# Up-projection weight sums moved to accumulating DMAs with a new product order, and the down-projection turned into ordinary tiled groups, with pool sizes retuned

A Trainium2 kernel in Tile, reviewed for correctness before it was run.

## The reference

~~~python
import math
import jax, jax.numpy as jnp
from jax import lax
import numpy as np
D_MODEL = 2048
BATCH = 1
SEQ = 512
DEPTH = 1
N_HEADS = 8
HEAD_DIM = 64
V_DIM = 2 * HEAD_DIM
ATTN_WIDTH = N_HEADS * V_DIM
Q_BLOCK = 128
CONV_CH = 1024
CONV_K = 31
D_FF = 5632
FFN_CONV_K = 3
PLE_DIM = 256
EPS = 1e-6
LN_EPS = 1e-5
Q_COLS = N_HEADS * 2 * HEAD_DIM
K_COLS = N_HEADS * 2 * HEAD_DIM
V_COLS = N_HEADS * V_DIM
GLU_COLS = 2 * CONV_CH
GATE_COLS = 2 * D_MODEL
IN_COLS = Q_COLS + K_COLS + V_COLS + GLU_COLS + GATE_COLS
kernel_name = "hybrid_diffattn_conformer_convffn_block"
def _rmsnorm(x, g):
    xf = x.astype(jnp.float32)
    y = xf * lax.rsqrt(jnp.mean(xf * xf, axis=-1, keepdims=True) + EPS)
    return (y * g.astype(jnp.float32)).astype(x.dtype)
def _layernorm(x, g, b):
    xf = x.astype(jnp.float32)
    mu = jnp.mean(xf, axis=-1, keepdims=True)
    var = jnp.mean(jnp.square(xf - mu), axis=-1, keepdims=True)
    y = (xf - mu) * lax.rsqrt(var + LN_EPS)
    return (y * g.astype(jnp.float32) + b.astype(jnp.float32)).astype(x.dtype)
def _causal_dwconv(x, w, b):
    k = w.shape[0]
    c = x.shape[-1]
    y = lax.conv_general_dilated(
        x, w[:, None, :].astype(x.dtype), window_strides=(1,), padding=[(k - 1, 0)],
        dimension_numbers=("NWC", "WIO", "NWC"), feature_group_count=c)
    return y + b.astype(x.dtype)
def _alibi_slopes():
    return jnp.exp2(-8.0 * jnp.arange(1, N_HEADS + 1, dtype=jnp.float32) / N_HEADS)
def _diff_attention(hq, hk, hv, lam, g_subln, lam_init):
    b, s = hq.shape[0], hq.shape[1]
    q = hq.reshape(b, s, N_HEADS, 2, HEAD_DIM).transpose(3, 0, 2, 1, 4)
    k = hk.reshape(b, s, N_HEADS, 2, HEAD_DIM).transpose(3, 0, 2, 1, 4)
    v = hv.reshape(b, s, N_HEADS, V_DIM).transpose(0, 2, 1, 3)
    n_blk = s // Q_BLOCK
    qb = q.reshape(2, b, N_HEADS, n_blk, Q_BLOCK, HEAD_DIM).transpose(3, 0, 1, 2, 4, 5)
    slopes = _alibi_slopes()
    k_pos = jnp.arange(s, dtype=jnp.int32)
    scale = HEAD_DIM ** -0.5
    def block(args):
        qi, i = args
        q_pos = i * Q_BLOCK + jnp.arange(Q_BLOCK, dtype=jnp.int32)
        dist = q_pos[:, None] - k_pos[None, :]
        bias = -slopes[:, None, None] * dist.astype(jnp.float32)[None]
        sc = jnp.einsum("nbhqd,nbhkd->nbhqk", qi, k).astype(jnp.float32) * scale + bias
        sc = jnp.where(dist >= 0, sc, -jnp.inf)
        pr = jax.nn.softmax(sc, axis=-1)
        a = pr[0] - lam * pr[1]
        return jnp.einsum("bhqk,bhke->bhqe", a.astype(v.dtype), v)
    out = lax.map(block, (qb, jnp.arange(n_blk, dtype=jnp.int32)))
    out = out.transpose(1, 0, 3, 2, 4).reshape(b, s, N_HEADS, V_DIM)
    out = _rmsnorm(out, g_subln) * (1.0 - lam_init)
    return out.reshape(b, s, ATTN_WIDTH)
def _conformer_conv(glu_in, conv_w, conv_b, ln_g, ln_b, w_br):
    a, g = jnp.split(glu_in, 2, axis=-1)
    u = a * jax.nn.sigmoid(g)
    u = _causal_dwconv(u, conv_w, conv_b)
    u = _layernorm(u, ln_g, ln_b)
    u = jax.nn.silu(u)
    return u @ w_br
def setup_inputs(seed: int = 0) -> dict:
    key = jax.random.key(seed)
    ks = jax.random.split(key, 26)
    f32 = jnp.float32
    L, D = DEPTH, D_MODEL
    def nrm(k, shape, fan_in):
        return jax.random.normal(k, shape, f32) * (fan_in ** -0.5)
    def gain(k, shape):
        return 1.0 + 0.02 * jax.random.normal(k, shape, f32)
    return {
        "x": jax.random.normal(ks[0], (BATCH, SEQ, D), f32),
        "p": jax.random.normal(ks[1], (DEPTH, BATCH, SEQ, PLE_DIM), f32),
        "g_mix": gain(ks[2], (L, D)),
        "w_in": nrm(ks[3], (L, D, IN_COLS), D),
        "lam_q1": 0.1 * jax.random.normal(ks[4], (L, HEAD_DIM), f32),
        "lam_k1": 0.1 * jax.random.normal(ks[5], (L, HEAD_DIM), f32),
        "lam_q2": 0.1 * jax.random.normal(ks[6], (L, HEAD_DIM), f32),
        "lam_k2": 0.1 * jax.random.normal(ks[7], (L, HEAD_DIM), f32),
        "g_subln": gain(ks[8], (L, V_DIM)),
        "w_attn_br": nrm(ks[9], (L, ATTN_WIDTH, D), ATTN_WIDTH),
        "conv_w": nrm(ks[10], (L, CONV_K, CONV_CH), CONV_K),
        "conv_b": 0.02 * jax.random.normal(ks[11], (L, CONV_CH), f32),
        "ln_g": gain(ks[12], (L, CONV_CH)),
        "ln_b": 0.02 * jax.random.normal(ks[13], (L, CONV_CH), f32),
        "w_conv_br": nrm(ks[14], (L, CONV_CH, D), CONV_CH),
        "w_o": nrm(ks[15], (L, D, D), D),
        "g_ffn": gain(ks[16], (L, D)),
        "w_up": nrm(ks[17], (L, D, 2 * D_FF), D),
        "ffn_conv_w": nrm(ks[18], (L, FFN_CONV_K, 2 * D_FF), FFN_CONV_K),
        "ffn_conv_b": 0.02 * jax.random.normal(ks[19], (L, 2 * D_FF), f32),
        "w_down": nrm(ks[20], (L, D_FF, D), D_FF),
        "g_ple": gain(ks[21], (L, D)),
        "w_ple_gate": nrm(ks[22], (L, D, D), D),
        "w_ple_proj": nrm(ks[23], (L, PLE_DIM, D), PLE_DIM),
        "g_final": gain(ks[24], (D,)),
    }
def reference(x, p, g_mix, w_in, lam_q1, lam_k1, lam_q2, lam_k2, g_subln, w_attn_br,
              conv_w, conv_b, ln_g, ln_b, w_conv_br, w_o, g_ffn, w_up, ffn_conv_w,
              ffn_conv_b, w_down, g_ple, w_ple_gate, w_ple_proj, g_final):
    splits = np.cumsum([Q_COLS, K_COLS, V_COLS, GLU_COLS, D_MODEL]).tolist()
    for l in range(DEPTH):
        lam_init = 0.8 - 0.6 * math.exp(-0.3 * l)
        lam = (jnp.exp(jnp.sum(lam_q1[l].astype(jnp.float32) * lam_k1[l].astype(jnp.float32)))
               - jnp.exp(jnp.sum(lam_q2[l].astype(jnp.float32) * lam_k2[l].astype(jnp.float32)))
               + lam_init)
        h = _rmsnorm(x, g_mix[l])
        z = h @ w_in[l]
        hq, hk, hv, glu_in, gate_a, gate_c = jnp.split(z, splits, axis=-1)
        attn = _diff_attention(hq, hk, hv, lam, g_subln[l], lam_init) @ w_attn_br[l]
        conv = _conformer_conv(glu_in, conv_w[l], conv_b[l], ln_g[l], ln_b[l], w_conv_br[l])
        merged = jax.nn.sigmoid(gate_a) * attn + jax.nn.sigmoid(gate_c) * conv
        x = x + merged @ w_o[l]
        h = _rmsnorm(x, g_ffn[l])
        u = _causal_dwconv(h @ w_up[l], ffn_conv_w[l], ffn_conv_b[l])
        ug, uv = jnp.split(u, 2, axis=-1)
        x = x + (jax.nn.silu(ug) * uv) @ w_down[l]
        h = _rmsnorm(x, g_ple[l])
        x = x + jax.nn.sigmoid(h @ w_ple_gate[l]) * (p[l].astype(x.dtype) @ w_ple_proj[l])
    return _rmsnorm(x, g_final)
_first_inputs = setup_inputs
def setup_inputs(seed=0):
    import zlib
    import numpy as np
    out = dict(_first_inputs(seed))
    spreads = {}
    factors = {'g_mix': 3.568,
     'lam_k1': 4.462,
     'lam_q2': 4.673,
     'g_subln': 6.867,
     'conv_b': 4.679,
     'ln_g': 8.0,
     'ln_b': 8.0,
     'g_ffn': 4.64,
     'ffn_conv_b': 4.599,
     'g_ple': 8.0,
     'g_final': 2.845}
    for name, (base, spread) in spreads.items():
        noise = np.random.default_rng([zlib.crc32(name.encode()), seed]).standard_normal(out[name].shape)
        drawn = base * np.exp(spread * noise) if base else spread * noise
        out[name] = __import__('jax').numpy.asarray(drawn.astype(out[name].dtype))
    for name, factor in factors.items():
        out[name] = (out[name] * factor).astype(out[name].dtype)
    return out
_drawn_inputs = setup_inputs
def setup_inputs(seed=0):
    import zlib
    import numpy as np
    out = dict(_drawn_inputs(seed))
    spreads = {}
    factors = {'g_subln': 26.354,
     'ln_g': 27.602,
     'ln_b': 26.389,
     'g_ple': 200.0,
     'g_final': 23.047,
     'g_ffn': 2.858,
     'ffn_conv_b': 2.811,
     'p': 8.0,
     'w_ple_gate': 8.0,
     'w_ple_proj': 8.0}
    for name, (base, spread) in spreads.items():
        noise = np.random.default_rng([zlib.crc32(name.encode()), seed]).standard_normal(out[name].shape)
        drawn = base * np.exp(spread * noise) if base else spread * noise
        out[name] = __import__('jax').numpy.asarray(drawn.astype(out[name].dtype))
    for name, factor in factors.items():
        out[name] = (out[name] * factor).astype(out[name].dtype)
    return out
~~~

## The kernel before

This version passed the check below.

Parts that the change does not touch are left out, as marked.

~~~python
from contextlib import ExitStack
import numpy as np
import concourse.bacc as bacc
import concourse.bass as bass
import concourse.tile as tile
from concourse import mybir
from concourse.bass_utils import run_bass_kernel_spmd
from concourse.masks import make_identity
F32 = mybir.dt.float32
F32R = mybir.dt.float32r
AF = mybir.ActivationFunctionType
ALU = mybir.AluOpType
AX = mybir.AxisListType
P = 128
S = 512
D = 2048
KD = D // P
NH = 8
CC = 1024
KC = CC // P
CK = 31
DFF = 5632
KF = DFF // P
PLE = 256
EPS = 1e-6
LN_EPS = 1e-5
LAM_INIT = 0.8 - 0.6
AHEAD, LP, LA = 16.0, 2, 4
OUTS = [[2 * g, 2 * g + 1, 2 * g + 8, 2 * g + 9] for g in range(4)]
PARTS = [12, 12, 10, 10]
H = S // 2
LEFT, RIGHT = slice(0, H), slice(H, S)
ORDER = [1, 2, 6, 5, 7, 3, 4]
ALL, TOK_A, TOK_B = slice(0, S), slice(0, 256), slice(256, S)
CB = 6
KEPT = 5
WARM = 8
OUT = [2, 4, 4, 4, 2]
SLOTS = 78
RAWS = 8
C_GFFN, C_GPLE, C_GFIN = 0, 16, 32
C_CW = 48
C_CB = C_CW + KC * CK
C_LG = C_CB + KC
C_LB = C_LG + KC
C_FW = C_LB + KC
C_FB = C_FW + 2 * KF * 3
C_GS = C_FB + 2 * KF
C_LAM = C_GS + 1
NPAR = C_LAM + 256
class Group:
    def __init__(self, w, rhs, evict, tok=False, before=None, ns=ALL, keep=None):
        self.ns = ns
        self.w, self.rhs, self.evict, self.tok, self.before = w, rhs, evict, tok, before
        self.n = w.shape[0]
        self.nm = w.shape[3] // P
        self.keep = keep
class Pair:
    n = 7
    def __init__(self, w, rhs, evict, before=None, after=None):
        self.w, self.rhs, self.evict, self.before, self.after = w, rhs, evict, before, after
        self.kh = w.shape[2]
        self.raw, self.cut, self.ps, self.c = {}, {}, {}, {}
class Kernel:
    def __init__(self, tc, ctx, t):
        self.tc, self.nc, self.t = tc, tc.nc, t
        pool = lambda name, bufs, **k: ctx.enter_context(tc.tile_pool(name=name, bufs=bufs, **k))
        self.const = pool("const", 1)
        self.slots = pool("slots", SLOTS)
        self.wraw = pool("wraw", RAWS)
        self.whi = pool("whi", 3)
        self.wlo = pool("wlo", 3)
        self.small = pool("small", 4)
        self.mm = pool("mm", 5, space=bass.MemoryType.PSUM)
        self.aux = pool("aux", 3, space=bass.MemoryType.PSUM)
        self.dram = pool("dram", 1, space=bass.MemoryType.DRAM)
        self.bg = []
    def A(self, dt=F32):
        return self.slots.tile([P, S], dt, tag="a", name="a")
    def X(self):
        return self.aux.tile([P, S], F32, tag="x", name="x")
    def sm(self, n=4, tag="s"):
        return self.small.tile([P, n], F32, tag=tag + str(n), name="sm")
    def D(self, name):
        return self.dram.tile([P, S], F32, tag=name, name=name)
    def load(self, out, in_):
        self.tc.keep_in_program_order(self.nc.sync.dma_start(out=out, in_=in_))
    def add_bg(self, gen, rate=1):
        self.bg.append((gen, rate))
        return gen
    def pump(self):
        for item in list(self.bg):
            gen, rate = item
            for _ in range(rate):
                try:
                    next(gen)
                except StopIteration:
                    self.bg.remove(item)
                    break
    def drain(self, gen):
        for item in list(self.bg):
            if item[0] is gen:
                for _ in gen:
                    pass
                if item in self.bg:
                    self.bg.remove(item)
    def split(self, src, scale=None):
        nc = self.nc
        hi, lo = self.A(F32R), self.A(F32R)
        if scale is None:
            nc.scalar.activation(hi, src, AF.Copy)
            nc.vector.tensor_tensor(lo, src, hi.bitcast(F32), op=ALU.subtract)
        else:
            nc.scalar.activation(hi, src, AF.Copy, scale=scale)
            nc.vector.scalar_tensor_tensor(lo, src, scale, hi.bitcast(F32), op0=ALU.mult, op1=ALU.subtract)
        return hi, lo
    def operands(self, T, q, b1, b2):
        nc = self.nc
        def put(p, src, sign=1.0):
            t = T[p][q] = self.A(F32R)
            if sign == 1.0:
                nc.scalar.activation(t[:, LEFT], src, AF.Copy)
                nc.vector.tensor_tensor(t[:, RIGHT], src, t.bitcast(F32)[:, LEFT], op=ALU.subtract)
            else:
                nc.scalar.activation(t[:, LEFT], src, AF.Copy, scale=sign)
                nc.vector.scalar_tensor_tensor(t[:, RIGHT], src, sign, t.bitcast(F32)[:, LEFT], op0=ALU.mult, op1=ALU.subtract)
        u, v = self.A(), self.A()
        nc.gpsimd.tensor_tensor(u[:, LEFT], b1[:, LEFT], b1[:, RIGHT], op=ALU.subtract)
        nc.gpsimd.tensor_tensor(v[:, LEFT], u[:, LEFT], b2[:, RIGHT], op=ALU.add)
        nc.gpsimd.tensor_tensor(u[:, RIGHT], b2[:, RIGHT], b1[:, RIGHT], op=ALU.subtract)
        nc.gpsimd.tensor_tensor(v[:, RIGHT], v[:, LEFT], b2[:, LEFT], op=ALU.subtract)
        put(1, b1[:, LEFT])
        yield
        put(2, b2[:, LEFT])
        yield
        put(6, v[:, LEFT], -1.0)
        yield
        put(5, u[:, LEFT])
        yield
        put(7, u[:, RIGHT])
        yield
        put(3, b2[:, RIGHT])
        yield
        put(4, v[:, RIGHT])
        yield
    def ones_times(self, parts):
        ps = self.X()
        for n, x in enumerate(parts):
            ins = self.nc.tensor.matmul(ps, lhsT=self.onesr, rhs=x, start=n == 0, stop=n == 1)
            if n == 0:
                self.tc.keep_in_program_order(ins)
        return ps
    def colsum(self, acc):
        nc = self.nc
        parts = self.split(acc)
        yield from self.rest(2)
        ps, d, ss = self.ones_times(parts), self.A(), self.sm()
        for j in range(4):
            nc.vector.tensor_tensor(d[:, j * P:(j + 1) * P], ps[:, j * P:(j + 1) * P], self.ident, op=ALU.mult)
        nc.vector.tensor_reduce(ss, d.rearrange("p (a b) -> p a b", a=4), axis=AX.X, op=ALU.add)
        return ss
# ... lines 162 to 164 left out
    def colsum_now(self, acc, js):
        nc = self.nc
        ps = self.X()
        for n, j in enumerate(js):
            nc.tensor.matmul(ps[:, n:n + 1], lhsT=acc[:, j * P:(j + 1) * P], rhs=self.ones[:, 0:1], start=True, stop=True)
        return ps[:, 0:len(js)]
    def rsqrt(self, ss, scale, eps, n=4):
        nc = self.nc
        v, r, a, r2 = (self.sm(n) for _ in range(4))
        nc.vector.tensor_scalar(v, ss, scale, eps, op0=ALU.mult, op1=ALU.add)
        nc.gpsimd.tensor_tensor(r, v, self.mhalf[:, :n], op=ALU.pow)
        nc.vector.scalar_tensor_tensor(a, v, -0.5, r, op0=ALU.mult, op1=ALU.mult)
        nc.vector.tensor_tensor(a, a, r, op=ALU.mult)
        nc.vector.scalar_tensor_tensor(r2, a, 1.5, r, op0=ALU.add, op1=ALU.mult)
        return r2
    def diag(self, r, n):
        nc = self.nc
        d = self.A()
        for j in range(n):
            nc.vector.tensor_scalar(d[:, j * P:(j + 1) * P], self.ident, r[:, j:j + 1], None, op0=ALU.mult)
        return d
    def bcast(self, r, n=4):
        parts = self.split(self.diag(r, 4))
        yield from self.rest(n)
        b = self.A()
# ... lines 190 to 195 left out
    def square_add(self, src, acc):
        nc = self.nc
        if acc is None:
            acc = self.A()
            nc.scalar.activation(acc, src, AF.Square)
        else:
            q = self.A()
            nc.scalar.activation(q, src, AF.Square)
            nc.vector.tensor_tensor(acc, acc, q, op=ALU.add)
        return acc
    def run(self, groups):
        nc = self.nc
        chunks = [(g, c) for g in groups for c in range(g.n)]
        raws, preps, tiles = {}, {}, {}
        begun = set()
        work = [g.kh * 0.347 if isinstance(g, Pair) else 1.36 * g.nm for g, _ in chunks]
        def cut(hi, lo, w):
            nc.scalar.activation(hi, w, AF.Copy)
            nc.vector.tensor_tensor(lo, w, hi.bitcast(F32), op=ALU.subtract)
        def dma(i, kks=(slice(0, 2),)):
            if i < len(chunks):
                g, c = chunks[i]
                if isinstance(g, Pair):
                    for h in {0: (0,), 1: (1,), 2: (2, 3)}.get(c, ()):
                        g.raw[h] = self.wraw.tile([P, g.kh, P], F32, tag="w", name="wraw")
                        self.load(out=g.raw[h], in_=g.w[h])
                    return
                if i not in raws:
                    raws[i] = self.wraw.tile([P, 2, S], F32, tag="w", name="wraw")
                for kk in kks:
                    self.load(out=raws[i][:, kk, :g.nm * P], in_=g.w[c][:, kk])
        def loads(i):
            t, j = 0.0, i + 1
            while j < len(chunks) and t < AHEAD and j < i + 7:
                if j not in begun:
                    begun.add(j)
                    dma(j)
                t += work[j]
                j += 1
        def sums(i):
            if i >= len(chunks) or not isinstance(chunks[i][0], Pair):
                return
            g, c = chunks[i]
            add = lambda o, x, y: nc.gpsimd.tensor_tensor(o, x, y, op=ALU.add)
            if c == 2:
                a11, a21, a22 = g.raw[0], g.raw[2], g.raw[3]
                s1 = g.raw[4] = self.wraw.tile([P, g.kh, P], F32, tag="w", name="wraw")
                add(s1, a21, a22)
                add(a21, a21, a11)
                add(a11, a11, s1)
            elif c == 5:
                add(g.raw[1], g.raw[1], g.raw[0])
        def prep(i, kks=(slice(0, 2),)):
            if i >= len(chunks):
                return
            g, c = chunks[i]
            if isinstance(g, Pair):
                hi = self.whi.tile([P, g.kh, P], F32R, tag="w", name="whi")
                lo = self.wlo.tile([P, g.kh, P], F32R, tag="w", name="wlo")
                cut(hi, lo, g.raw[{1: 0, 2: 1, 6: 0, 5: 4, 7: 2, 3: 1, 4: 3}[ORDER[c]]])
                g.cut[c] = hi, lo
                return
            raw = raws[i]
            n = g.nm * P
            if g.keep is not None and c < KEPT:
                preps[i] = [self.A(F32R) for _ in range(2)], [self.A(F32R) for _ in range(2)]
                for hi, lo, w in zip(*preps[i], (raw[:, 0], raw[:, 1])):
                    cut(hi, lo, w)
                return
            if i not in preps:
                tiles[i] = (self.whi.tile([P, 2, S], F32R, tag="w", name="whi"),
                            self.wlo.tile([P, 2, S], F32R, tag="w", name="wlo"))
                preps[i] = [[x[:, kk] for kk in range(2)] for x in tiles[i]]
            hi, lo = tiles[i]
            for kk in kks:
                cut(hi[:, kk, :n], lo[:, kk, :n], raw[:, kk, :n])
        loadx = self.start(dma, prep)
        begun.update(range(3))
        for i, (g, c) in enumerate(chunks):
            for _ in range(2):
                next(loadx, None)
            loads(i)
            prep(i + LP)
            sums(i + LA)
            raws.pop(i, None)
            tiles.pop(i, None)
            if c == 0 and g.before:
                g.before()
            if isinstance(g, Pair):
                self.pair_step(g, c)
                self.pump()
                continue
            if c == 0:
                g.ps = [self.mm.tile([P, S], F32, tag="m", name="m") for _ in range(g.nm)]
            wh, wl = preps.pop(i)
            if g.keep is not None:
                g.keep.append((wh, wl))
            for kk in range(2):
                k = 2 * c + kk
# ... lines 295 to 301 left out
        for m in range(g.nm):
            g.ps[m] = self.mm.tile([P, S], F32, tag="m", name="m")
# ... lines 304 to 307 left out
                    self.pump()
            g.evict(m, g.ps[m])
    def pair_step(self, g, c):
        nc, p = self.nc, ORDER[c]
        name = {1: "b", 6: "b", 7: "b", 4: "b", 2: "a", 5: "c", 3: "c"}[p]
        new = name not in g.ps
        if new:
            g.ps[name] = self.mm.tile([P, S], F32, tag="m", name="m")
        ps = g.ps[name]
        hi, lo = g.cut.pop(c)
        for k in range(g.kh):
            t = g.rhs(p, k)
            nc.tensor.matmul(ps, lhsT=hi[:, k], rhs=t, start=new and k == 0, stop=False, skip_group_check=True)
            nc.tensor.matmul(ps[:, LEFT], lhsT=lo[:, k], rhs=t[:, LEFT], start=False, stop=k == g.kh - 1, skip_group_check=True)
        if p in (1, 6, 5, 4):
            x = g.c[p] = self.A()
            nc.scalar.activation(x, ps, AF.Copy)
        elif p == 2:
            nc.vector.tensor_tensor(g.c[1], ps, g.c[1], op=ALU.add)
        elif p == 7:
            nc.vector.tensor_tensor(g.c[5], ps, g.c[5], op=ALU.add)
        else:
            nc.vector.tensor_tensor(g.c[6], ps, g.c[6], op=ALU.add)
        if p == 4:
            g.evict(g.c[1], g.c[6], g.c[4], g.c[5])
        if g.after:
            g.after(c)
    def products(self, g, m, k, wh, wl, first, last):
        nc = self.nc
        xh, xl = g.rhs(k)
        ms = slice(m * P, (m + 1) * P)
        if g.tok:
            a = ((xh[:, ms], wh), (xh[:, ms], wl), (xl[:, ms], wh))
        else:
            a = ((wh[:, ms], xh[:, g.ns]), (wh[:, ms], xl[:, g.ns]), (wl[:, ms], xh[:, g.ns]))
        out = g.ps[m] if g.tok else g.ps[m][:, :g.ns.stop - g.ns.start]
        for n, (l, r) in enumerate(a):
            nc.tensor.matmul(out, lhsT=l, rhs=r, start=first and n == 0, stop=last and n == 2)
    def start(self, dma, prep):
        nc, t = self.nc, self.t
        gm = self.const.tile([P, KD], F32, name="gm")
        nc.scalar.dma_start(out=gm, in_=t["g_mix"])
        warm = self.const.tile([P, 1], F32, name="warm")
# ... lines 351 to 356 left out
        self.xs, xr = [], []
        def load(k):
            xr.append(self.A())
            self.load(out=xr[k], in_=t["xT"][:, k, :])
            self.xs.append(self.split(xr[k], gm[:, k:k + 1]))
        def rest():
            for k in range(4, KD):
                load(k)
                yield
        for kk in range(2):
            load(kk)
            dma(0, [kk])
            prep(0, [kk])
        for k in range(2, 4):
            load(k)
        for i in range(1, 3):
            dma(i)
            if i < LP:
                prep(i)
        self.ident = self.const.tile([P, P], F32, name="ident")
        make_identity(nc, self.ident)
        self.ones = self.const.tile([P, P], F32, name="ones")
        nc.gpsimd.memset(self.ones, 1.0)
        self.onesr = self.const.tile([P, P], F32R, name="onesr")
        nc.vector.tensor_copy(self.onesr, self.ones)
        self.mhalf = self.const.tile([P, 4], F32, name="mhalf")
        nc.gpsimd.memset(self.mhalf, -0.5)
        self.par = self.const.tile([P, NPAR], F32, name="par")
        def stats():
            acc = None
            for k in range(KD):
                while len(xr) <= k:
                    yield
                if k == 8:
                    self.constants()
                acc = self.square_add(xr[k], acc)
                xr[k] = None
                if k < 6 or k % 2:
                    yield
            ss = yield from self.colsum(acc)
            self.r1 = self.rsqrt(ss, 1.0 / D, EPS)
            self.rb1 = yield from self.bcast(self.r1)
        self.g_stats = self.add_bg(stats())
        return rest()
    def constants(self):
        nc, t = self.nc, self.t
        self.load(out=self.par, in_=t["par"])
        self.dist = self.const.tile([P, S], F32, name="dist")
        nc.gpsimd.iota(self.dist, pattern=[[-1, S]], base=384, channel_multiplier=1, allow_small_or_imprecise_dtypes=True)
        nc.gpsimd.affine_select(out=self.dist, in_=self.dist, pattern=[[-1, S]], compare_op=ALU.is_ge, fill=1e37, base=384, channel_multiplier=1)
        lp, ls = self.const.tile([P, 128], F32, name="lamp"), self.sm(2)
        for c in range(2):
            o = C_LAM + 128 * c
            nc.vector.tensor_tensor(lp[:, 64 * c:64 * c + 64], self.par[:, o:o + 64], self.par[:, o + 64:o + 128], op=ALU.mult)
        nc.vector.tensor_reduce(ls, lp.rearrange("p (a b) -> p a b", a=2), axis=AX.X, op=ALU.add)
        le = self.sm(2)
        nc.scalar.activation(le, ls, AF.Exp)
        self.nlam = self.const.tile([P, 1], F32, name="nlam")
        nc.vector.tensor_tensor(self.nlam, le[:, 1:2], le[:, 0:1], op=ALU.subtract)
        nc.vector.tensor_scalar(self.nlam, self.nlam, -LAM_INIT, None, op0=ALU.add)
        self.gsub = self.const.tile([P, 1], F32, name="gsub")
        nc.vector.tensor_scalar(self.gsub, self.col(C_GS), 1.0 - LAM_INIT, None, op0=ALU.mult)
    def col(self, c):
        return self.par[:, c:c + 1]
    def attention(self):
# ... lines 422 to 424 left out
        def scores(h, i):
            q, (kh, kl) = self.q[h], self.k[h]
            w = (i + 1) * P
            if i == 0:
# ... lines 429 to 431 left out
            bias = live[h][0]
            nm, sums, rc = self.sm(2, "nm"), self.sm(2, "su"), self.sm(2, "rc")
            es = []
            for c in range(2):
                s = self.X()
                n = max(w, 256)
                nc.tensor.matmul(s[:, :n], lhsT=q[c][:, i * P:(i + 1) * P], rhs=kh[c][:, :n], start=True, stop=False)
                nc.tensor.matmul(s[:, :n], lhsT=q[c][:, i * P:(i + 1) * P], rhs=kl[c][:, :n], start=False, stop=True)
                e = self.A()
                nc.vector.tensor_tensor_reduce(out=e[:, :w], in0=s[:, :w], in1=bias[:, 384 - i * P:S], scale=-0.125, scalar=3.0e38,
                                               op0=ALU.add, op1=ALU.min, accum_out=nm[:, c:c + 1])
                nc.scalar.activation(e[:, :w], e[:, :w], AF.Exp, scale=-1.0, bias=nm[:, c:c + 1], accum_out=sums[:, c:c + 1])
                es.append(e)
            nc.vector.reciprocal(rc, sums)
# ... lines 446 to 457 left out
        def values(h, i):
# ... lines 459 to 466 left out
            sq = self.small.tile([P, P], F32, tag="sq", name="sq")
# ... lines 468 to 547 left out
    def build(self):
# ... lines 549 to 553 left out
        rhs_x = lambda k: self.xs[k]
        def ev_v(half):
            def f(ps):
                vs = [self.A() for _ in ps]
# ... lines 558 to 564 left out
        def scale_v(vs, src):
            for tb in range(4):
                nc.vector.tensor_scalar(vs[tb], src[tb], self.r1[:, tb:tb + 1], None, op0=ALU.mult)
        def scaled(ps, rb):
            a = self.A()
            nc.vector.tensor_tensor(a, ps, rb, op=ALU.mult)
# ... lines 571 to 634 left out
        def ev_conv(mg):
            def chain(zs):
                for m, z in zs:
                    nc.vector.tensor_tensor(z, z, ga.pop(m), op=ALU.add)
# ... lines 639 to 675 left out
        def ev_res(mg):
            def chain():
                h = {}
                for m in OUTS[mg]:
# ... lines 680 to 682 left out
                    x1d[m] = self.D(f"x1d{m}")
                    self.load(out=x1d[m], in_=xr[m])
                    yield
                for q in OUTS[mg][:2]:
                    ops = self.operands(T2, q, h[q], h[q + 8])
                    if mg < 2:
                        yield from ops
                    else:
                        later.append(ops)
            def f(ps):
                for m, p in zip(OUTS[mg], ps):
                    nc.vector.tensor_tensor(xr[m], p, xr[m], op=ALU.add)
                self.chain(chain())
            return f
        def scales():
# ... lines 698 to 708 left out
        for mg in range(4):
            groups.append(Group(t["w_o"][mg], lambda k: ms[k], ev_res(mg), before=load_res(mg)))
        ps_, pjd = [], {}
        def load_p():
            for k in range(2):
                a = self.A()
                self.load(out=a, in_=t["pT"][:, k, :])
                ps_.append(self.split(a))
        def ev_proj(mg):
            def f(ps):
                if mg == 0:
                    self.finish_chains()
                    self.chain(scales())
                for m in range(4):
                    z = self.A()
                    if m % 2:
                        nc.scalar.activation(z, ps[m], AF.Copy)
                    else:
                        nc.vector.tensor_copy(z, ps[m])
                    pjd[4 * mg + m] = self.D(f"pjd{4 * mg + m}")
                    self.load(out=pjd[4 * mg + m], in_=z)
                for ops in later:
                    next(ops, None)
                    next(ops, None)
            return f
        for mg in range(4):
            groups.append(Group(t["w_proj"][mg], lambda k: ps_[k], ev_proj(mg)))
        hid = {}
        def fold(c, eng):
            eng.tensor_tensor(c[:, LEFT], c[:, LEFT], c[:, RIGHT], op=ALU.add)
        def first_up():
            for ops in later:
                for _ in ops:
                    pass
        def ev_up(j):
            def chain(c11, c12, c21, c22):
                ys = []
                for l, r, rb, ch in ((c11, c12, self.rb2, j), (c21, c22, self.nrb2, KF + j)):
                    u, y = self.A(), self.A()
                    nc.vector.tensor_tensor(u[:, LEFT], l[:, LEFT], l[:, RIGHT], op=ALU.add)
                    nc.vector.tensor_tensor(u[:, RIGHT], r[:, LEFT], r[:, RIGHT], op=ALU.add)
                    nc.gpsimd.tensor_tensor(u, u, rb, op=ALU.mult)
                    yield
                    w = C_FW + 3 * ch
                    nc.scalar.activation(y, u, AF.Identity, scale=self.col(w + 2), bias=self.col(C_FB + ch))
                    for s in (1, 2):
                        nc.vector.scalar_tensor_tensor(y[:, s:], u[:, :S - s], self.col(w + 2 - s), y[:, s:], op0=ALU.mult, op1=ALU.add)
                    ys.append(y)
                    yield
                yg, yv = ys
                nc.scalar.activation(yg, yg, AF.Silu)
                nc.vector.tensor_tensor(yg, yg, yv, op=ALU.mult)
                hid[j] = self.D(f"hid{j}")
                self.load(out=hid[j], in_=yg)
                yield
            def f(*c):
                self.finish_chains()
                self.chain(chain(*c))
            return f
        Tp = [{p: {} for p in ORDER} for _ in PARTS]
        F0 = [sum(PARTS[:i]) for i in range(len(PARTS))]
        builders = [None] * len(PARTS)
        def builder(pi):
            n = PARTS[pi] // 2
            b = {}
            def fetch(q):
                if q < n:
                    for f in (F0[pi] + q, F0[pi] + n + q):
                        b[f] = self.A()
                        self.load(out=b[f], in_=hid[f])
            fetch(0)
            yield
            for q in range(n):
                fetch(q + 1)
                for _ in self.operands(Tp[pi], q, b[F0[pi] + q], b[F0[pi] + n + q]):
                    pass
                yield
        def begin(pi):
            def f():
                builders[pi] = builder(pi)
                next(builders[pi], None)
                next(builders[pi], None)
            return f
        def build(pi):
            def f(c):
                if c < 6:
                    next(builders[pi], None)
            return f
        def ready(pi, mg):
            def f():
                if mg == 0:
                    for _ in builders[pi]:
                        pass
                if pi == 0:
                    for m in (2 * mg, 2 * mg + 1):
                        self.x1[m] = self.A()
                        self.load(out=self.x1[m], in_=x1d[m])
                if pi + 1 < len(PARTS) and mg == 7:
                    begin(pi + 1)()
            return f
        for j in range(KF):
            last = j == KF - 1
            groups.append(Pair(t["w_up"][j], lambda p, k: T2[p][k], ev_up(j),
                               before=first_up if j == 0 else begin(0) if last else None,
                               after=build(0) if last else None))
        def ev_down(pi, mg):
            def chain(c11, c12, c21, c22):
                for c in (c11, c12, c21, c22):
                    fold(c, nc.vector)
                yield
                for m, l, r, op in ((2 * mg, c11, c12, ALU.add), (2 * mg + 1, c21, c22, ALU.subtract)):
                    x = self.x1[m]
                    for half, c in ((LEFT, l), (RIGHT, r)):
                        nc.gpsimd.tensor_tensor(x[:, half], x[:, half], c[:, LEFT], op=op)
                    yield
            def f(*c):
                self.finish_chains()
                self.chain(chain(*c))
            return f
        for pi, n in enumerate(PARTS):
            for mg in range(8):
                last = pi + 1 < len(PARTS) and mg == 7
                groups.append(Pair(t[f"w_down{pi}"][mg], lambda p, k, pi=pi: Tp[pi][p][k], ev_down(pi, mg),
                                   before=ready(pi, mg), after=build(pi + 1) if last else None))
        h2, pj = {}, {}
        def split_x1():
            for k in range(KD):
                if k == KD - 2:
                    self.finish_chains()
                h2[k] = self.split(self.x1[k], self.col(C_GPLE + k))
                self.nacc = self.square_add(self.x1[k], self.nacc)
                if k % 2:
                    yield
            yield from stats("rb3")()
        def begin_gate():
            self.g_split = self.add_bg(split_x1())
            next(self.g_split)
            next(self.g_split)
        def load_pj(mg):
            def f():
                if mg == 0:
                    begin_gate()
                for m in range(4 * mg, 4 * mg + 4):
                    pj[m] = self.A()
                    self.load(out=pj[m], in_=pjd[m])
            return f
        def ev_gate2(m0, ns=ALL):
            def chain(zs):
                for m, z in zs:
                    z = z[:, ns]
                    x = self.x1[m][:, ns]
                    nc.scalar.activation(z, z, AF.Sigmoid)
                    nc.vector.tensor_tensor(z, z, pj[m][:, ns], op=ALU.mult)
                    nc.vector.tensor_tensor(z, z, x, op=ALU.add)
                    if m == 0:
                        self.nacc = self.A()
                        nc.scalar.activation(self.nacc, z, AF.Square)
                    else:
                        q = self.A()[:, ns]
                        nc.scalar.activation(q, z, AF.Square)
                        nc.vector.tensor_tensor(self.nacc[:, ns], self.nacc[:, ns], q, op=ALU.add)
                    nc.scalar.activation(x, z, AF.Copy, scale=self.col(C_GFIN + m))
                    yield
                if m == KD - 1:
                    yield from final(ns)
            def f(ps):
                if m0 == 0:
                    self.drain(self.g_split)
                zs = []
                for m, p in enumerate(ps):
                    z = self.A()
                    nc.vector.tensor_tensor(z[:, ns], p[:, :ns.stop - ns.start], self.rb3[:, ns], op=ALU.mult)
                    zs.append((m0 + m, z))
                self.chain(chain(zs))
            return f
        def final(ns):
            js = range(ns.start // P, ns.stop // P)
            n = ns.stop - ns.start
            r = self.rsqrt(self.colsum_now(self.nacc, js), 1.0 / D, EPS, len(js))
            rb = self.bcast_now(r, len(js))
            yield
            m = 0
            for w in OUT:
                o = self.wraw.tile([P, 4, 256], F32, tag="w", name="o")
                for x in range(w):
                    nc.vector.tensor_tensor(o[:, x], rb[:, :n], self.x1[m + x][:, ns], op=ALU.mult)
                nc.sync.dma_start(out=t["out"][m:m + w, :, ns].rearrange("m p n -> p m n"), in_=o[:, :w])
                m += w
                yield
        kept = []
        for mg in range(4):
            groups.append(Group(t["w_gate"][mg], lambda k: h2[k], ev_gate2(4 * mg, TOK_A if mg == 3 else ALL),
                                ns=TOK_A if mg == 3 else ALL, keep=kept if mg == 3 else None, before=load_pj(mg)))
        self.again = Group(t["w_gate"][3], lambda k: h2[k], lambda m, ps: ev_gate2(12 + m, TOK_B)([ps]), ns=TOK_B, keep=kept)
        self.again.ps = {}
        self.g_attn = self.add_bg(self.attention())
        self.g_conv = self.add_bg(self.conv(), 3)
        self.run(groups)
        self.finish_chains()
    def chain(self, gen):
        self.chains.append(self.add_bg(gen, 2))
    def finish_chains(self):
        for c in self.chains:
            self.drain(c)
        self.chains = []
def _chunks(w):
    k, m = w.shape
    return np.ascontiguousarray(w.reshape(k // 256, 2, P, m // S, S).transpose(3, 0, 2, 1, 4))
def _cols(v):
    return v.reshape(-1, v.shape[-1] // P, P).transpose(2, 1, 0).reshape(P, -1)
def kernel(x, p, g_mix, w_in, lam_q1, lam_k1, lam_q2, lam_k2, g_subln, w_attn_br, conv_w, conv_b, ln_g, ln_b, w_conv_br,
           w_o, g_ffn, w_up, ffn_conv_w, ffn_conv_b, w_down, g_ple, w_ple_gate, w_ple_proj, g_final):
    wi = w_in[0]
    q, k, v, glu, gates = wi[:, :1024], wi[:, 1024:2048], wi[:, 2048:3072], wi[:, 3072:5120], wi[:, 5120:]
    cols = []
    for kind, a in (("v", 0), ("qk", 0), ("qk", 2), ("v", 512), ("qk", 4), ("qk", 6)):
        if kind == "v":
            cols.append(v[:, a:a + 512])
        else:
            cols += [q[:, a * P:(a + 2) * P], k[:, a * P:(a + 2) * P]]
    for i in range(4):
        cols += [glu[:, 256 * i:256 * i + 256], glu[:, 1024 + 256 * i:1024 + 256 * i + 256]]
    cols.append(gates)
    o_cols = np.concatenate([np.arange(P * m, P * m + P) for g in OUTS for m in g])
    up = w_up[0].reshape(2, KD // 2, P, 2, KF, P).transpose(4, 3, 0, 2, 1, 5).reshape(KF, 4, P, KD // 2, P)
    down, f0 = {}, 0
    for pi, n in enumerate(PARTS):
        w = w_down[0][f0 * P:(f0 + n) * P].reshape(2, n // 2, P, KD // 2, 2, P)
        down[f"w_down{pi}"] = w.transpose(3, 4, 0, 2, 1, 5).reshape(KD // 2, 4, P, n // 2, P)
        f0 += n
    lam = np.concatenate([lam_q1[0], lam_k1[0], lam_q2[0], lam_k2[0]])
    par = np.concatenate([_cols(g_ffn[0]), _cols(g_ple[0]), _cols(g_final), _cols(conv_w[0]), _cols(conv_b[0]),
                          _cols(ln_g[0]), _cols(ln_b[0]), _cols(ffn_conv_w[0]), _cols(ffn_conv_b[0]), _cols(g_subln[0]),
                          np.broadcast_to(lam, (P, 256))], axis=1)
    arrays = {
        "xT": x[0].T.reshape(KD, P, S).transpose(1, 0, 2),
        "pT": p[0, 0].T.reshape(PLE // P, P, S).transpose(1, 0, 2),
        "g_mix": _cols(g_mix[0]),
        "par": par,
        "w_in": _chunks(np.concatenate(cols, axis=1)),
        "w_attn": _chunks(w_attn_br[0]),
        "w_conv": _chunks(w_conv_br[0]),
        "w_o": _chunks(w_o[0][:, o_cols]),
        "w_up": up,
        **down,
        "w_gate": _chunks(w_ple_gate[0]),
        "w_proj": _chunks(w_ple_proj[0]),
    }
    arrays = {n: np.ascontiguousarray(a) for n, a in arrays.items()}
    nc = bacc.Bacc("TRN2", target_bir_lowering=False, num_devices=1, dynamic_dma_scratch_size=1024)
    t = {n: nc.dram_tensor(n, a.shape, F32, kind="ExternalInput").ap() for n, a in arrays.items()}
    t["out"] = nc.dram_tensor("out", (KD, P, S), F32, kind="ExternalOutput").ap()
    with tile.TileContext(nc) as tc, ExitStack() as ctx:
        Kernel(tc, ctx, t).build()
    r = run_bass_kernel_spmd(nc, [arrays], core_ids=[0])
    o = r.results[0]["out"]
    return np.ascontiguousarray(o.reshape(D, S).T).reshape(1, S, D)
~~~

## The change

The change frees GpSimd from elementwise work in the FFN. The weight combinations of the seven-product up-projection are built by accumulating DMAs straight from DRAM, and operand preparation moves to VectorE. A separate cut order, `CUTS`, lets each weight sum land before it is split into high and low parts. The down-projection becomes plain three-product groups over split hidden tiles, fetched one part ahead. Slot counts are rebalanced to pay for a fourth weight buffer on each side.

~~~diff
--- before.py
+++ after.py
@@ -24,21 +24,22 @@
 PLE = 256
 EPS = 1e-6
 LN_EPS = 1e-5
 LAM_INIT = 0.8 - 0.6
-AHEAD, LP, LA = 16.0, 2, 4
+AHEAD = 16.0
 OUTS = [[2 * g, 2 * g + 1, 2 * g + 8, 2 * g + 9] for g in range(4)]
-PARTS = [12, 12, 10, 10]
+PARTS = [12, 12, 12, 8]
 H = S // 2
 LEFT, RIGHT = slice(0, H), slice(H, S)
-ORDER = [1, 2, 6, 5, 7, 3, 4]
+ORDER = [1, 5, 6, 2, 7, 3, 4]
+CUTS = [5, 1, 2, 6, 7, 3, 4]
 ALL, TOK_A, TOK_B = slice(0, S), slice(0, 256), slice(256, S)
 CB = 6
-KEPT = 5
+KEPT = 4
 WARM = 8
 OUT = [2, 4, 4, 4, 2]
-SLOTS = 78
-RAWS = 8
+SLOTS = 75
+RAWS = 7
 C_GFFN, C_GPLE, C_GFIN = 0, 16, 32
 C_CW = 48
 C_CB = C_CW + KC * CK
 C_LG = C_CB + KC
@@ -67,10 +68,10 @@
         pool = lambda name, bufs, **k: ctx.enter_context(tc.tile_pool(name=name, bufs=bufs, **k))
         self.const = pool("const", 1)
         self.slots = pool("slots", SLOTS)
         self.wraw = pool("wraw", RAWS)
-        self.whi = pool("whi", 3)
-        self.wlo = pool("wlo", 3)
+        self.whi = pool("whi", 4)
+        self.wlo = pool("wlo", 4)
         self.small = pool("small", 4)
         self.mm = pool("mm", 5, space=bass.MemoryType.PSUM)
         self.aux = pool("aux", 3, space=bass.MemoryType.PSUM)
         self.dram = pool("dram", 1, space=bass.MemoryType.DRAM)
@@ -124,12 +125,12 @@
             else:
                 nc.scalar.activation(t[:, LEFT], src, AF.Copy, scale=sign)
                 nc.vector.scalar_tensor_tensor(t[:, RIGHT], src, sign, t.bitcast(F32)[:, LEFT], op0=ALU.mult, op1=ALU.subtract)
         u, v = self.A(), self.A()
-        nc.gpsimd.tensor_tensor(u[:, LEFT], b1[:, LEFT], b1[:, RIGHT], op=ALU.subtract)
-        nc.gpsimd.tensor_tensor(v[:, LEFT], u[:, LEFT], b2[:, RIGHT], op=ALU.add)
-        nc.gpsimd.tensor_tensor(u[:, RIGHT], b2[:, RIGHT], b1[:, RIGHT], op=ALU.subtract)
-        nc.gpsimd.tensor_tensor(v[:, RIGHT], v[:, LEFT], b2[:, LEFT], op=ALU.subtract)
+        nc.vector.tensor_tensor(u[:, LEFT], b1[:, LEFT], b1[:, RIGHT], op=ALU.subtract)
+        nc.vector.tensor_tensor(v[:, LEFT], u[:, LEFT], b2[:, RIGHT], op=ALU.add)
+        nc.vector.tensor_tensor(u[:, RIGHT], b2[:, RIGHT], b1[:, RIGHT], op=ALU.subtract)
+        nc.vector.tensor_tensor(v[:, RIGHT], v[:, LEFT], b2[:, LEFT], op=ALU.subtract)
         put(1, b1[:, LEFT])
         yield
         put(2, b2[:, LEFT])
         yield
@@ -206,18 +207,19 @@
     def run(self, groups):
         nc = self.nc
         chunks = [(g, c) for g in groups for c in range(g.n)]
         raws, preps, tiles = {}, {}, {}
-        begun = set()
+        begun, new = set(), []
         work = [g.kh * 0.347 if isinstance(g, Pair) else 1.36 * g.nm for g, _ in chunks]
         def cut(hi, lo, w):
             nc.scalar.activation(hi, w, AF.Copy)
             nc.vector.tensor_tensor(lo, w, hi.bitcast(F32), op=ALU.subtract)
         def dma(i, kks=(slice(0, 2),)):
             if i < len(chunks):
                 g, c = chunks[i]
                 if isinstance(g, Pair):
-                    for h in {0: (0,), 1: (1,), 2: (2, 3)}.get(c, ()):
+                    h = {5: 2, 1: 0, 2: 1, 4: 3}.get(CUTS[c])
+                    if h is not None:
                         g.raw[h] = self.wraw.tile([P, g.kh, P], F32, tag="w", name="wraw")
                         self.load(out=g.raw[h], in_=g.w[h])
                     return
                 if i not in raws:
@@ -228,33 +230,34 @@
             t, j = 0.0, i + 1
             while j < len(chunks) and t < AHEAD and j < i + 7:
                 if j not in begun:
                     begun.add(j)
+                    new.append(j)
                     dma(j)
                 t += work[j]
                 j += 1
-        def sums(i):
-            if i >= len(chunks) or not isinstance(chunks[i][0], Pair):
-                return
-            g, c = chunks[i]
-            add = lambda o, x, y: nc.gpsimd.tensor_tensor(o, x, y, op=ALU.add)
-            if c == 2:
-                a11, a21, a22 = g.raw[0], g.raw[2], g.raw[3]
-                s1 = g.raw[4] = self.wraw.tile([P, g.kh, P], F32, tag="w", name="wraw")
-                add(s1, a21, a22)
-                add(a21, a21, a11)
-                add(a11, a11, s1)
-            elif c == 5:
-                add(g.raw[1], g.raw[1], g.raw[0])
+        def add(g, to, h):
+            nc.gpsimd.dma_start(out=g.raw[to], in_=g.w[h], accum_op=ALU.add)
+        firsts = []
+        def sums():
+            while firsts:
+                add(firsts.pop(), 2, 3)
+            firsts.extend(chunks[j][0] for j in new if isinstance(chunks[j][0], Pair) and chunks[j][1] == 0)
+            new.clear()
         def prep(i, kks=(slice(0, 2),)):
             if i >= len(chunks):
                 return
             g, c = chunks[i]
             if isinstance(g, Pair):
                 hi = self.whi.tile([P, g.kh, P], F32R, tag="w", name="whi")
                 lo = self.wlo.tile([P, g.kh, P], F32R, tag="w", name="wlo")
-                cut(hi, lo, g.raw[{1: 0, 2: 1, 6: 0, 5: 4, 7: 2, 3: 1, 4: 3}[ORDER[c]]])
-                g.cut[c] = hi, lo
+                p = CUTS[c]
+                while c == 0 and (firsts or new):
+                    sums()
+                cut(hi, lo, g.raw[{5: 2, 6: 2, 3: 2, 1: 0, 7: 0, 2: 1, 4: 3}[p]])
+                g.cut[p] = hi, lo
+                if p in (5, 1, 6):
+                    add(g, *{5: (2, 0), 1: (0, 2), 6: (2, 1)}[p])
                 return
             raw = raws[i]
             n = g.nm * P
             if g.keep is not None and c < KEPT:
@@ -270,14 +273,17 @@
             for kk in kks:
                 cut(hi[:, kk, :n], lo[:, kk, :n], raw[:, kk, :n])
         loadx = self.start(dma, prep)
         begun.update(range(3))
+        cuts = 1
         for i, (g, c) in enumerate(chunks):
             for _ in range(2):
                 next(loadx, None)
+            sums()
             loads(i)
-            prep(i + LP)
-            sums(i + LA)
+            while cuts < min(i + (3 if isinstance(g, Pair) else 2), len(chunks) - 1):
+                cuts += 1
+                prep(cuts)
             raws.pop(i, None)
             tiles.pop(i, None)
             if c == 0 and g.before:
                 g.before()
@@ -313,9 +319,9 @@
         new = name not in g.ps
         if new:
             g.ps[name] = self.mm.tile([P, S], F32, tag="m", name="m")
         ps = g.ps[name]
-        hi, lo = g.cut.pop(c)
+        hi, lo = g.cut.pop(p)
         for k in range(g.kh):
             t = g.rhs(p, k)
             nc.tensor.matmul(ps, lhsT=hi[:, k], rhs=t, start=new and k == 0, stop=False, skip_group_check=True)
             nc.tensor.matmul(ps[:, LEFT], lhsT=lo[:, k], rhs=t[:, LEFT], start=False, stop=k == g.kh - 1, skip_group_check=True)
@@ -370,9 +376,9 @@
         for k in range(2, 4):
             load(k)
         for i in range(1, 3):
             dma(i)
-            if i < LP:
+            if i < 2:
                 prep(i)
         self.ident = self.const.tile([P, P], F32, name="ident")
         make_identity(nc, self.ident)
         self.ones = self.const.tile([P, P], F32, name="ones")
@@ -746,9 +752,9 @@
                 for l, r, rb, ch in ((c11, c12, self.rb2, j), (c21, c22, self.nrb2, KF + j)):
                     u, y = self.A(), self.A()
                     nc.vector.tensor_tensor(u[:, LEFT], l[:, LEFT], l[:, RIGHT], op=ALU.add)
                     nc.vector.tensor_tensor(u[:, RIGHT], r[:, LEFT], r[:, RIGHT], op=ALU.add)
-                    nc.gpsimd.tensor_tensor(u, u, rb, op=ALU.mult)
+                    nc.vector.tensor_tensor(u, u, rb, op=ALU.mult)
                     yield
                     w = C_FW + 3 * ch
                     nc.scalar.activation(y, u, AF.Identity, scale=self.col(w + 2), bias=self.col(C_FB + ch))
                     for s in (1, 2):
@@ -764,78 +770,50 @@
             def f(*c):
                 self.finish_chains()
                 self.chain(chain(*c))
             return f
-        Tp = [{p: {} for p in ORDER} for _ in PARTS]
         F0 = [sum(PARTS[:i]) for i in range(len(PARTS))]
-        builders = [None] * len(PARTS)
-        def builder(pi):
-            n = PARTS[pi] // 2
-            b = {}
-            def fetch(q):
-                if q < n:
-                    for f in (F0[pi] + q, F0[pi] + n + q):
-                        b[f] = self.A()
-                        self.load(out=b[f], in_=hid[f])
-            fetch(0)
-            yield
-            for q in range(n):
-                fetch(q + 1)
-                for _ in self.operands(Tp[pi], q, b[F0[pi] + q], b[F0[pi] + n + q]):
-                    pass
+        hs = {}
+        def fetch(pi):
+            raw = {}
+            for f in range(F0[pi], F0[pi] + PARTS[pi] + 2):
+                if f < F0[pi] + PARTS[pi]:
+                    raw[f] = self.A()
+                    self.load(out=raw[f], in_=hid[f])
+                if f - 2 >= F0[pi]:
+                    hs[f - 2] = self.split(raw.pop(f - 2))
                 yield
-        def begin(pi):
-            def f():
-                builders[pi] = builder(pi)
-                next(builders[pi], None)
-                next(builders[pi], None)
-            return f
-        def build(pi):
-            def f(c):
-                if c < 6:
-                    next(builders[pi], None)
-            return f
+        for j in range(KF):
+            groups.append(Pair(t["w_up"][j], lambda p, k: T2[p][k], ev_up(j), before=first_up if j == 0 else None))
+        builders = {}
         def ready(pi, mg):
             def f():
                 if mg == 0:
+                    if pi == 0:
+                        self.finish_chains()
+                        builders[0] = fetch(0)
                     for _ in builders[pi]:
                         pass
                 if pi == 0:
-                    for m in (2 * mg, 2 * mg + 1):
+                    for m in range(4 * mg, 4 * mg + 4):
                         self.x1[m] = self.A()
                         self.load(out=self.x1[m], in_=x1d[m])
-                if pi + 1 < len(PARTS) and mg == 7:
-                    begin(pi + 1)()
-            return f
-        for j in range(KF):
-            last = j == KF - 1
-            groups.append(Pair(t["w_up"][j], lambda p, k: T2[p][k], ev_up(j),
-                               before=first_up if j == 0 else begin(0) if last else None,
-                               after=build(0) if last else None))
-        def ev_down(pi, mg):
-            def chain(c11, c12, c21, c22):
-                for c in (c11, c12, c21, c22):
-                    fold(c, nc.vector)
-                yield
-                for m, l, r, op in ((2 * mg, c11, c12, ALU.add), (2 * mg + 1, c21, c22, ALU.subtract)):
-                    x = self.x1[m]
-                    for half, c in ((LEFT, l), (RIGHT, r)):
-                        nc.gpsimd.tensor_tensor(x[:, half], x[:, half], c[:, LEFT], op=op)
-                    yield
-            def f(*c):
-                self.finish_chains()
-                self.chain(chain(*c))
+                if mg == 1 and pi + 1 < len(PARTS):
+                    builders[pi + 1] = self.add_bg(fetch(pi + 1))
+            return f
+        def ev_down(mg):
+            def f(ps):
+                for m in range(4):
+                    z = self.x1[4 * mg + m]
+                    nc.vector.tensor_tensor(z, ps[m], z, op=ALU.add)
             return f
         for pi, n in enumerate(PARTS):
-            for mg in range(8):
-                last = pi + 1 < len(PARTS) and mg == 7
-                groups.append(Pair(t[f"w_down{pi}"][mg], lambda p, k, pi=pi: Tp[pi][p][k], ev_down(pi, mg),
-                                   before=ready(pi, mg), after=build(pi + 1) if last else None))
+            for mg in range(4):
+                groups.append(Group(t["w_down"][mg][F0[pi] // 2:(F0[pi] + n) // 2], lambda k, pi=pi: hs[F0[pi] + k],
+                                    ev_down(mg), before=ready(pi, mg)))
         h2, pj = {}, {}
         def split_x1():
             for k in range(KD):
-                if k == KD - 2:
-                    self.finish_chains()
                 h2[k] = self.split(self.x1[k], self.col(C_GPLE + k))
                 self.nacc = self.square_add(self.x1[k], self.nacc)
                 if k % 2:
                     yield
@@ -930,13 +908,8 @@
         cols += [glu[:, 256 * i:256 * i + 256], glu[:, 1024 + 256 * i:1024 + 256 * i + 256]]
     cols.append(gates)
     o_cols = np.concatenate([np.arange(P * m, P * m + P) for g in OUTS for m in g])
     up = w_up[0].reshape(2, KD // 2, P, 2, KF, P).transpose(4, 3, 0, 2, 1, 5).reshape(KF, 4, P, KD // 2, P)
-    down, f0 = {}, 0
-    for pi, n in enumerate(PARTS):
-        w = w_down[0][f0 * P:(f0 + n) * P].reshape(2, n // 2, P, KD // 2, 2, P)
-        down[f"w_down{pi}"] = w.transpose(3, 4, 0, 2, 1, 5).reshape(KD // 2, 4, P, n // 2, P)
-        f0 += n
     lam = np.concatenate([lam_q1[0], lam_k1[0], lam_q2[0], lam_k2[0]])
     par = np.concatenate([_cols(g_ffn[0]), _cols(g_ple[0]), _cols(g_final), _cols(conv_w[0]), _cols(conv_b[0]),
                           _cols(ln_g[0]), _cols(ln_b[0]), _cols(ffn_conv_w[0]), _cols(ffn_conv_b[0]), _cols(g_subln[0]),
                           np.broadcast_to(lam, (P, 256))], axis=1)
@@ -949,14 +922,14 @@
         "w_attn": _chunks(w_attn_br[0]),
         "w_conv": _chunks(w_conv_br[0]),
         "w_o": _chunks(w_o[0][:, o_cols]),
         "w_up": up,
-        **down,
+        "w_down": _chunks(w_down[0]),
         "w_gate": _chunks(w_ple_gate[0]),
         "w_proj": _chunks(w_ple_proj[0]),
     }
     arrays = {n: np.ascontiguousarray(a) for n, a in arrays.items()}
-    nc = bacc.Bacc("TRN2", target_bir_lowering=False, num_devices=1, dynamic_dma_scratch_size=1024)
+    nc = bacc.Bacc("TRN2", target_bir_lowering=False, num_devices=1, dynamic_dma_scratch_size=2048)
     t = {n: nc.dram_tensor(n, a.shape, F32, kind="ExternalInput").ap() for n, a in arrays.items()}
     t["out"] = nc.dram_tensor("out", (KD, P, S), F32, kind="ExternalOutput").ap()
     with tile.TileContext(nc) as tc, ExitStack() as ctx:
         Kernel(tc, ctx, t).build()
~~~

## The check

The check is the build for the chip, then a run in the instruction-level simulator with its race detector on. The run must end, and the outputs must be finite and agree with the reference within bounds. The ways it can end:

A. it passes
B. a data race: two accesses to the same memory (SBUF, PSUM or DRAM) that nothing orders, a PSUM bank conflict among them
C. a semaphore race: a wait that different increments can meet, or an increment or clear that is not ordered with a wait and can change what the wait sees
D. deadlock or hang: instructions wait on each other for ever, whether the build finds the cycle, the simulator stops, or the run times out
E. NaN or inf turns up in an output or on the way
F. wrong values: finite, but they differ from the reference by more than the check allows
G. a read of memory that was never written or still holds another tile's data, or an access out of bounds
H. the build refuses the kernel: no space, an operand or instruction that the hardware rules do not allow, or a check of the builder such as low-precision accumulation
I. the chip stops the program with an error

## The review, before the run

**Weight algebra.** Loads put a21 in `raw[2]`, a11 in `raw[0]`, a12 in `raw[1]` and a22 in `raw[3]`.
- `add(firsts.pop(), 2, 3)` gives a21+a22 for product 5.
- After cut 5, `(2, 0)` gives a11+a21+a22 for product 6.
- After cut 1, `(0, 2)` gives a11+a21 for product 7.
- After cut 6, `(2, 1)` adds a12 for product 3.

These are the old sums. `while c == 0 and (firsts or new): sums()` forces the first add ahead of cut 5. Only chunks 0 to 2 bypass `new`, and they are not Pairs.

**Product order.** With `ORDER = [1, 5, 6, 2, 7, 3, 4]`:
- bank "b" holds P1, P1+P6, then +P7, then +P4;
- bank "c" holds P5, then +P3;
- `g.c[1]` exists before product 2, `g.c[5]` before 7 and `g.c[6]` before 3.

Three `mm` banks of five are live at once.

**Order on the raw tiles.** Each accumulating DMA follows a load (write after write), all but the first add also follow the ACT and DVE readers in `cut` (write after read), and a later cut reads its result. All are accesses to one tile, so Tile supplies the waits. The DMA is issued from GpSimd, as the Trainium skill's "DMA: Bandwidth & Descriptors" requires for accumulation. Dtypes match, and each row is 1024 fp32, under the 2048-element limit given there.

**`whi`/`wlo`, 4 slots.** A Pair step cuts up to chunk i+3. Live cut indices by step:
- step 0: {0,1,2,3}
- step 1: {0,2,3,4}
- step 2: {2,3,4,5}
- step 3: {2,4,5,6}
- step 4: {4,5,6,0'}

There are never five. `self.again` reuses uncopied chunks 4 to 7 from these pools; `KEPT = 4` leaves exactly four.

**`wraw`, 7 slots.** Pair work is 8×0.347 = 2.78, so loads run six chunks ahead. Counting in code order gives at most about five live tiles. A blocked load waits only on cuts whose inputs were loaded earlier.

**Down-projection.** `_chunks(w_down[0])` is (4, 22, P, 2, S). The slices 0:6, 6:12, 12:18 and 18:22 give `n` of 6, 6, 6, 4 and `nm` of 4. Row block 2c+kk matches `hs[F0[pi] + k]`. `self.x1` is loaded once at `pi == 0` and accumulated by `ev_down`. The old second-row subtraction belonged to the seven-product form and rightly goes. `ready(0, 0)` calls `self.finish_chains()` before fetching, so `hid[43]` is stored first in the trace. Eviction is direct, so removing `finish_chains` from `split_x1` is safe.

**`slots`, 75.**
- Up-projection: 56 operands + 2 scales + about 10 = 68.
- Down-projection: 24 + 24 split tiles, 16 `x1` and 3 raw = 67.
- Gate, last group: 16 `x1` + 32 `h2` + 16 kept + 4 `pj` + 4 `z` + `nacc`, `rb3` and one square = 75, exactly full.

The old gate used four more kept slots with three more in the pool, so the new one is looser by one. At the last `w_o` group the count is near 73 to 75 (32 merged, 28 operands, 8 residual, `nacc`, 4 for `ps_`). There `w_o` matmuls release merged tiles without needing a blocked tile.

**SBUF size.** Slots fall 6 KiB, `wraw` falls 4, `whi`/`wlo` rise 8 and scratch rises 1. The net is 1 KiB less than a version that fitted.

**SWDGE ring.** 128 rows over 16 engines need 9 write descriptors per engine. At 16 bytes each, 2048 bytes hold 128.

**Numerics.** The direct three-product down-projection should be no less accurate than the seven-product form. The up-projection only changes the order of weight additions. `ps[m]` is fully written before it is read.

**Least trust.** The cut from 78 to 75 slots in the early attention and convolution phases, whose code is partly not shown. A shortage there would be a build-time slot deadlock. The accumulating DMA path is second, since it is new to this kernel.

Chances: A 73%, B 4%, C 2%, D 9%, E 1%, F 4%, G 1%, H 5%, I 1%.

Forecast: A

## The result

The version passed the check. It also gave the right result on a Trainium2 chip.

## An earlier try

An earlier version of this change gave wrong values:

~~~text
output 0 (1, 512, 2048): relative error 1.205e-01 (under 2e-2 is asked for); farthest at (0, 493, 2046): -0.3907581865787506 for 109.23880767822266
~~~

From that version to this one:

~~~diff
--- before.py
+++ after.py
@@ -233,30 +233,32 @@
                     begun.add(j)
                     new.append(j)
                     dma(j)
                 t += work[j]
                 j += 1
         def add(g, to, h):
             nc.gpsimd.dma_start(out=g.raw[to], in_=g.w[h], accum_op=ALU.add)
         firsts = []
         def sums():
-            for g in firsts:
-                add(g, 2, 3)
-            firsts[:] = [chunks[j][0] for j in new if isinstance(chunks[j][0], Pair) and chunks[j][1] == 0]
+            while firsts:
+                add(firsts.pop(), 2, 3)
+            firsts.extend(chunks[j][0] for j in new if isinstance(chunks[j][0], Pair) and chunks[j][1] == 0)
             new.clear()
         def prep(i, kks=(slice(0, 2),)):
             if i >= len(chunks):
                 return
             g, c = chunks[i]
             if isinstance(g, Pair):
                 hi = self.whi.tile([P, g.kh, P], F32R, tag="w", name="whi")
                 lo = self.wlo.tile([P, g.kh, P], F32R, tag="w", name="wlo")
                 p = CUTS[c]
+                while c == 0 and (firsts or new):
+                    sums()
                 cut(hi, lo, g.raw[{5: 2, 6: 2, 3: 2, 1: 0, 7: 0, 2: 1, 4: 3}[p]])
                 g.cut[p] = hi, lo
                 if p in (5, 1, 6):
                     add(g, *{5: (2, 0), 1: (0, 2), 6: (2, 1)}[p])
                 return
             raw = raws[i]
             n = g.nm * P
             if g.keep is not None and c < KEPT:
                 preps[i] = [self.A(F32R) for _ in range(2)], [self.A(F32R) for _ in range(2)]
@@ -270,23 +272,23 @@
             hi, lo = tiles[i]
             for kk in kks:
                 cut(hi[:, kk, :n], lo[:, kk, :n], raw[:, kk, :n])
         loadx = self.start(dma, prep)
         begun.update(range(3))
         cuts = 1
         for i, (g, c) in enumerate(chunks):
             for _ in range(2):
                 next(loadx, None)
+            sums()
             loads(i)
             while cuts < min(i + (3 if isinstance(g, Pair) else 2), len(chunks) - 1):
                 cuts += 1
                 prep(cuts)
-            sums()
             raws.pop(i, None)
             tiles.pop(i, None)
             if c == 0 and g.before:
                 g.before()
             if isinstance(g, Pair):
                 self.pair_step(g, c)
                 self.pump()
                 continue
             if c == 0:
~~~

## Why

**What decides.** The earlier try printed a relative error of 1.205e-01 and this version passed. Between them only the handling of `sums()` changed: its position, its list handling and a new loop in `prep`. So the riskiest place is the order of three actions on `raw[2]` of a Pair: the load of a21, the add of a22, and the cut for product 5.

**Where the earlier try broke.** Let J be the first `w_up` chunk. Just before it stand the four one-chunk `w_proj` groups, each with work 1.36 × 4 = 5.44.

- At i = J-3, `loads` reaches J with t = 10.88, and J+1 with t = 13.66. The loop `while cuts < min(i + (3 if isinstance(g, Pair) else 2), ...)` cuts up to J-1. The trailing `sums()` found `firsts` empty and only queued the group.
- At i = J-2, still an ordinary group, the cuts reach J. `prep(J)` cut `raw[2]` while it held a21 alone, and then issued `add(g, 2, 0)`. Only afterwards did `sums()` add a22.

Product 5 of group 0 therefore used a21 in place of a21+a22. Product 6 still got all three terms, because both adds were issued before its cut and their order changes only the rounding.

In steady Pair trips a first chunk is loaded at j-6, its add is issued at j-5, and it is cut at j-3. Only the first group was wrong.

**Match with the printed error.** P5 enters `g.c[6]` through bank "c" and `g.c[5]` through its own copy. `g.evict(g.c[1], g.c[6], g.c[4], g.c[5])` passes these as c12 and c22, which fill `u[:, RIGHT]`. The damage is confined to tokens 256 to 511 of `hid[0]`, and the farthest printed point is token 493. The size of the error was not derived.

**Why it holds now.** `while c == 0 and (firsts or new): sums()` stands before the cut. At J-2, `firsts` holds the group, so the add is issued before the cut reads the tile. At that point `new` holds only J+2 and J+3, chunks of the same Pair, and `firsts.extend` takes only chunks with c == 0, so draining `new` there brings in no later group.

Moving `sums()` ahead of `loads(i)` would not have been enough by count. It queues the group at J-2 and adds at J-1, one trip after the cut. That variant was not run.

**Why no race was reported.** Load, add and cut touch one tile, and Tile orders them as the code writes them. A wrong order in the Python is enforced just as faithfully. The same tracking orders the later adds `{5: (2, 0), 1: (0, 2), 6: (2, 1)}[p]`, each issued after the cut that needs the old value.

**Other places.**
- `g.cut` is keyed by product, since `CUTS` and `ORDER` differ. Had `pair_step` kept `g.cut.pop(c)`, the first step would have found no entry, since no product is numbered 0.
- `whi` and `wlo` have four slots, and the live cuts reach exactly four, for example {0,2,3,4} at step 1. Three could not hold that set at once; whether that would only delay a cut or do worse was not run.
- `KEPT = 4` leaves four of the eight gate chunks in those pools, again exactly four.
- `ev_down` adds all rows. The old `ALU.subtract` on the second row belonged to the seven-product form, and keeping it would flip the sign of the products added to those rows.

**Not settled.** The margin in `SLOTS = 75` and `RAWS = 7` is not shown; the run says only that they suffice. The separate effects of the three edits to `sums()` were not run.

## On a chip

This version also gave the right result on a Trainium2 chip, so its accumulating DMAs worked there; how often it was run is not shown. The Trainium skill's "DMA: Bandwidth & Descriptors" says an accumulate reads its destination and writes it later with nothing holding the bytes in between, so correctness rests on the waits around each add. Timing and speed are settled by nothing shown.

## The review in hindsight

The forecast was right. The deciding step was "`while c == 0 and (firsts or new): sums()` forces the first add ahead of cut 5". That is the line that by count separates this version from the one with wrong values. The review also checked that only chunks 0 to 2 bypass `new`, and that the four add targets rebuild the old sums.

The flaw is that it quoted the line without finding the trip that needs it. It counted lookahead only inside the Pairs ("loads run six chunks ahead"), where the delayed add arrives in time anyway. At the `w_proj` boundary the lookahead is three chunks and the cut comes one trip after the load. Counting those trips would have shown that the first group's product 5 depends on the line.

"Least trust" went to the slot count and then to the accumulating DMA path as such, not to when the first add is issued. The live sets for `whi`/`wlo` and the net SBUF figure were worked out with numbers, and the passing build does not contradict them.

## What to carry to other kernels

When a load, an in-place update and a read are issued by separate lookahead rules, count the trips at the boundary where the kind of work changes, not only in the steady state. Automatic ordering keeps the order in which the code issues accesses, so an update that should precede its reader but is issued after it can give wrong values with no race report. Issuing the pending updates directly before the read, as in `prep`, puts every update already queued ahead of the read in code order, however far ahead the loads run; a load that bypasses the queue is not covered, and the waits themselves still come from the automatic ordering.
